# A change to a kernel

A Trainium2 kernel in raw Bass. Each change is traced through the code before it is run; then its result is given, and at the end why.

## The inputs

From the reference program:

~~~python
D_MODEL = 2048
BATCH = 1
SEQ = 256
DEPTH = 1
CHUNK = 64
N_MEM = 256
N_BRANCH = 3
D_CONV = D_MODEL // 2
CONV_WIDTH = 31
ATTN_HEAD_DIM = 64
D_ATTN = D_MODEL // 2
N_ATTN_HEADS = D_ATTN // ATTN_HEAD_DIM
LEFT_CHUNKS = 8
BAND = LEFT_CHUNKS + 1
MAX_REL = 256
N_MEM_HEADS = 4
D_MEM = D_MODEL // 2
MEM_HEAD_DIM = D_MEM // N_MEM_HEADS
D_FF = ((8 * D_MODEL // 3 + 255) // 256) * 256
FFN_CONV_WIDTH = 3
D_IN = 2 * D_CONV + 3 * D_ATTN + D_MEM + N_BRANCH * D_MODEL
SPLITS = (2 * D_CONV, 2 * D_CONV + 3 * D_ATTN, 2 * D_CONV + 3 * D_ATTN + D_MEM)
EPS = 1e-6
NEG_INF = -1e30
HEAD_DIM = 64
N_MIXERS = 4
HEADS_PER_MIXER = 8
GROUP_WIDTH = HEADS_PER_MIXER * HEAD_DIM
MIX_WIDTH = N_MIXERS * GROUP_WIDTH
N_HEADS_TOTAL = N_MIXERS * HEADS_PER_MIXER
SCALE = HEAD_DIM ** -0.5
REL_BUCKETS = 32
REL_MAX_DIST = 2048
DILATED_CONFIGS = ((128, 1), (512, 4), (2048, 16))
SWA_WINDOW = 128
SWA_KV_HEADS = 2
MOBA_BLOCK = 256
MOBA_TOPK = 3
NSA_KV_HEADS = 2
NSA_CMP_BLOCK = 32
def setup_inputs(seed=0):
    out = dict(first_inputs(seed))
    for name, value in second_inputs(seed + 1).items():
        if name != "x":
            out[name + "_2"] = value
    return out
def setup_inputs(seed=0):
    import zlib
    import numpy as np
    out = dict(_drawn_inputs(seed))
    spreads = {}
    factors = {'mem_norm_g': 7.987,
     'gate_b': 2.787,
     'conv_b': 2.804,
     'conv_ln_b': 5.496,
     'rel_bias': 4.691,
     'ffn_conv_b': 2.709,
     'norm1_g_2': 8.0,
     'norm2_g_2': 3.362,
     'nsa_pe_k_2': 8.0,
     'nsa_cmp_w1_k_2': 2.932,
     'nsa_cmp_w2_k_2': 2.779,
     'sinks_2': 64.0,
     'mix_norm_g_2': 8.0,
     'final_g_2': 7.968}
    for name, (base, spread) in spreads.items():
        noise = np.random.default_rng([zlib.crc32(name.encode()), seed]).standard_normal(out[name].shape)
        drawn = base * np.exp(spread * noise) if base else spread * noise
        out[name] = __import__('jax').numpy.asarray(drawn.astype(out[name].dtype))
    for name, factor in factors.items():
        out[name] = (out[name] * factor).astype(out[name].dtype)
    return out
~~~

## The kernel

This version passes the check below. Parts that the changes do not touch are left out, as marked.

~~~python
from contextlib import ExitStack, contextmanager
import numpy as np
import concourse.bass as bass
from concourse import mybir
F32 = mybir.dt.float32
F32R = mybir.dt.float32r
U32 = mybir.dt.uint32
ALU = mybir.AluOpType
ACT = mybir.ActivationFunctionType
AX = mybir.AxisListType
P = 128
S = 256
D = 2048
DC = D // P
# ... lines 15 to 21 left out
NE = 16
EPS = 1e-6
NEG = -1e30
NCMP = (S - 32) // 16 + 1
RAW = 4
SPL = 4
AHEAD = SPL - 1
POOLC = 75
SCRATCH = 2048
POOL_AT = SCRATCH + 128
# ... lines 32 to 44 stand in the diff
OWN = owners()
NT = len(OWN)
BASE = {}
_at = 0
for _name, _n, _ in PHASES:
    BASE[_name] = _at
    _at += _n
EXPERTS = [(0, 0)]
# ... lines 53 to 66 left out
PCOL = {}
# ... lines 68 to 71 left out
NPAR = _at
# ... lines 73 to 79 left out
    def count(self):
        return self.plus(self.k + 1, self.n)
# ... lines 82 to 103 left out
def wait(eng, sem, value):
    if not isinstance(value, int) or value > 0:
        eng.wait_ge(sem, value)
# ... lines 107 to 113 left out
        out.append(dict(kind="sink", q=4 + h // 2, half=h % 2, k=8, v=9, row=8 + g, head=g))
# ... lines 115 to 117 left out
        out.append(dict(kind="causal", k=10, v=10, gate=3 * g + 1, part=0, **base))
        out.append(dict(kind="causal", k=11, v=11, gate=3 * g + 2, part=1, **base))
        out.append(dict(kind="cmp", k=None, v=None, gate=3 * g, part=2, **base))
    for h in range(8):
        out.append(dict(kind="causal", q=h // 2, half=h % 2, k=h // 2, v=h // 2, row=h))
    for h in range(8):
        out.append(dict(kind="causal", q=8 + h // 2, half=h % 2, k=4 + h // 2, v=4 + h // 2, row=16 + h))
    return out
SECOND_UNITS = second_units()
# ... lines 127 to 134 stand in the diff
        out += [("rows", Q2 + q + c, 0.125) for c in range(4)] + [("rows", K2 + 4 * m + c, 1.0) for c in range(4)]
        out += [("quad", V2 + 4 * m, c) for c in range(4)]
    return out + [("out", m, c) for m in "bdac" for c in range(4)]
SECOND = second_tiles()
def second_slots():
    out, at = [], 0
    for kind, _, c in SECOND:
        out.append(at)
        at = at if kind == "quad" and c < 3 else 1 - at
    return out
SLOT2 = second_slots()
# ... lines 146 to 164 stand in the diff
def bias_dmas(unit):
    return {"mem": 0, "cmp": 0, "local": 4}.get(unit["kind"], 2)
def bias_total(u):
    return sum(bias_dmas(x) for x in ALL_UNITS[u % 2:u + 1:2])
NORMS = [("mem", 16), ("x", 16), ("lnmean", 8), ("lnvar", 8), ("ffn", 16), ("final", 16),
         ("norm1", 16), ("mixb", 4), ("mixd", 4), ("mixa", 4), ("mixc", 4), ("norm2", 16), ("final2", 16)]
NORM_AT = {n: k for k, (n, _) in enumerate(NORMS)}
# ... lines 172 to 185 left out
def split_end(name):
    return sum(SPLIT_AT[name])
ADA_FIRST = 6
ADA_EACH = 9
# ... lines 190 to 196 stand in the diff
        def ps(name, shape):
            return ctx.enter_context(nc.psum_tensor(name, shape, F32))
# ... lines 199 to 205 left out
        w_hi = sb("w_hi", [P, SPL, 2048], F32R)
        w_lo = sb("w_lo", [P, SPL, 2048], F32R)
        a_hi = sb("a_hi", [P, DC, S], F32R)
        a_lo = sb("a_lo", [P, DC, S], F32R)
        h_hi = sb("h_hi", [P, 4, S], F32R)
        h_lo = sb("h_lo", [P, 4, S], F32R)
        par = sb("par", [P, NPAR])
        ones = sb("ones", [P, P])
        ident = sb("ident", [P, P])
# ... lines 215 to 224 left out
        psT = ps("psT", [P, 2, 1024])
        psY = ps("psY", [P, 4, 512])
        psS = psY[:, 0:2, :]
        psP = psY[:, 2, :]
        psO = psY[:, 3, :]
        psN = psO[:, 0:S]
        psF = psT[:, 0, 0:S]
        psM = psO[:, S:2 * S]
        landed = [sem(f"tile_landed{s}") for s in range(RAW)]
# ... lines 234 to 248 stand in the diff
                 "first_out", "mean_sums", "cmp_sums"]
        W = {n: sem(n) for n in names}
        bias_landed = [sem(f"bias_landed{i}") for i in range(2)]
        ada_landed = [sem(f"ada_landed{i}") for i in range(3)]
        def pc(name, j=None, n=1):
            at, width = PCOL[name]
# ... lines 255 to 257 left out
        def chunks(a, n):
            return pool[:, a:a + n, :]
        def flat(a, n):
            return pool[:, a:a + n, :].rearrange("p c s -> p (c s)")
# ... lines 262 to 264 left out
        SQ = 64
# ... lines 266 to 268 left out
        H = 32
# ... lines 270 to 276 stand in the diff
        XT = 0
        GDRAW, RRAW = 60, 60
# ... lines 279 to 289 left out
        sinks, esink = col(8), col(8)
        gd = col(48)
# ... lines 292 to 295 left out
        rb, grp = col(NE), col(NE)
        aff = col(2 * NE)
        w8, m8, g8 = col(8), col(16), col(16)
        score, emask, picked = col(2 * NE), col(2 * NE), col(2 * NE)
        pair, gi2, one_hot, gid, best = col(8), col(2), col(8), col(4), col(4)
# ... lines 301 to 303 left out
        c_x, c_u, c_g = col(2 * NCMP), col(2 * NCMP), col(2 * NCMP)
        block = ctx.enter_context(nc.Block())
        @block.sync
        def _(sp):
# ... lines 308 to 366 left out
                ffn_loads(Tile(f0 + 12, i, 12), i, None)
# ... lines 368 to 374 stand in the diff
            sp.wait_ge(W["group_ids"], 1)
# ... lines 376 to 381 left out
                    sp.dma_start(raw[:, t.k % RAW, :], tiles[group[s] * 48 + (BASE["moe"] + 12 * j + 4 * part + k)])\
# ... lines 383 to 394 left out
        def _(act):
# ... lines 396 to 423 left out
            def token_major(name, dest):
                for s in range(2):
                    t = Tile(BASE[name] + 4 * s)
                    for k in range(4):
                        split(t + k + AHEAD)
                    token_sums(t, s, dest + 4 * s)
            def others(name, n):
# ... lines 431 to 443 stand in the diff
                act.wait_ge(W["variance_ready"], NORM_AT[name] + 1)
                nc.scalar.activation(var[:, :], var[:, :], ACT.Sqrt).then_inc(W["std_ready"], 1)
            def norm(name, src, sq=SQ, after=None, first_tiles=False):
                squares(name, src, sq, after)
                if first_tiles:
                    for k in range(AHEAD):
                        split(Tile(k))
                std(name)
# ... lines 452 to 494 left out
            norm("mem", MEMX, first_tiles=True)
# ... lines 496 to 599 left out
            def mix_hi(m):
                name, q = "mix" + m, Q2 + MIX_Q[m]
                if m == "d":
                    act.wait_ge(used, BASE["wout"])
                for c in range(4):
# ... lines 605 to 610 stand in the diff
                    split(t + AHEAD)
                for m in "bdac":
                    if n == MIX_STEP[m] + 1:
# ... lines 614 to 644 stand in the diff
                nc.scalar.activation(flat(XT + 2 * n, 2), psT[:, n % 4 // 2, 512 * (n % 2):512 * (n % 2) + 512], ACT.Copy)\
# ... lines 646 to 709 left out
        def _(pe):
# ... lines 711 to 714 left out
            def three(ps_out, w, x_hi, x_lo, k, first, last):
                slot = w.k % SPL
                wh, wl = w_hi[:, slot, k * P:k * P + P], w_lo[:, slot, k * P:k * P + P]
                nc.tensor.matmul(ps_out, wh, x_hi, start=first, stop=False)
                nc.tensor.matmul(ps_out, wh, x_lo, start=False, stop=False)
                return nc.tensor.matmul(ps_out, wl, x_hi, start=False, stop=last)
            def chunk_split(name, k):
                if name:
                    pe.wait_ge(W["act_lo_ready"], SPLIT_AT[name][0] + k + 1)
# ... lines 724 to 729 left out
            def token_major(t):
                begin(t)
                slot = t.k % SPL
                for tt in range(2):
                    dst = psT[:, t.k % 2, tt * P:tt * P + P]
                    for k in range(DC):
                        xh, xl = a_hi[:, k, tt * P:tt * P + P], a_lo[:, k, tt * P:tt * P + P]
                        wh, wl = w_hi[:, slot, k * P:k * P + P], w_lo[:, slot, k * P:k * P + P]
                        nc.tensor.matmul(dst, xh, wh, start=k == 0, stop=False)
                        nc.tensor.matmul(dst, xh, wl, start=False, stop=False)
                        last = nc.tensor.matmul(dst, xl, wh, start=False, stop=k == DC - 1)
                last.then_inc(used, 1)
# ... lines 742 to 783 left out
            def norm(name, sq=SQ, into=psN):
                n = dict(NORMS)[name]
                wait(pe, W["variance_ready"], NORM_AT[name])
                for g in range(n // 4):
                    at = SQ_AT[name] + g
                    pe.wait_ge(W["squares_ready"], at + 1)
                    for c in range(4):
                        last = nc.tensor.matmul(into, ones[:, :], pool[:, sq + 4 * (at % 2) + c, :],
                                                start=g == 0 and c == 0, stop=g == n // 4 - 1 and c == 3)
                    last.then_inc(W["sums_part"], 1)
            def outs_before(units, u):
                return sum(x.get("part") in (None, 2) for x in units[:u])
# ... lines 796 to 902 left out
            pe.wait_ge(L["tables"], 48)
            nc.tensor.matmul(psP[0:32, :], flat(Q2, 1)[0:32, 0:32], flat(Q2 + 1, 2)[0:32, :], start=True, stop=True)\
                .then_inc(W["bias_rows"], 1)
# ... lines 906 to 932 stand in the diff
                    nc.tensor.matmul(psP[:, 0:2 * NCMP], flat(28, 1)[:, 0:P], c_g, start=True, stop=True)\
                        .then_inc(W["cmp_out"], 1)
                    return
                pe.wait_ge(W["cmp_ready"], 1)
                for j in range(2):
# ... lines 938 to 977 stand in the diff
                pe.wait_ge(W["squares_ready"], SQ_AT[name] + 1)
                for c in range(4):
# ... lines 980 to 1012 stand in the diff
                tt = n // 4
# ... lines 1014 to 1021 left out
            tri = flat(TRI, 1)[:, P:2 * P]
# ... lines 1023 to 1152 left out
        def _(dve):
            step = Tally(W["dve_step"])
            def link(ins):
                dve.wait_ge(step.sem, step.add(ins))
# ... lines 1157 to 1177 left out
            def act_lo(name, src, dst, bias=None):
                for c in range(SPLIT_AT[name][1]):
                    dve.wait_ge(W["act_hi_ready"], SPLIT_AT[name][0] + c + 1)
                    nc.vector.scalar_tensor_tensor(a_lo[:, dst + c, :], one(name, src, c),
                                                   zero if bias is None else bias[:, c:c + 1],
                                                   a_hi[:, dst + c, :].bitcast(F32), ALU.add, ALU.subtract)\
# ... lines 1184 to 1202 stand in the diff
                        wait(dve, W["probs_transposed"], at + u - 3)
                        if bias_dmas(unit):
                            dve.wait_ge(bias_landed[slot], 16 * bias_total(at + u))
                        for qt in range(2):
                            w = {"mem": S, "cmp": NCMP}.get(unit["kind"], S if qt else P)
                            j = 2 * ((at + u) % 4) + qt
                            src = psS[:, slot, qt * S:qt * S + w]
                            if unit["kind"] == "mem":
                                link(nc.vector.reduce_max(mx[:, j:j + 1], src, AX.X))
                            else:
                                add = cm_add[:, qt * NCMP:qt * NCMP + NCMP] if unit["kind"] == "cmp" else \
# ... lines 1214 to 1217 left out
                        if unit["kind"] == "sink":
                            h = unit["head"]
                            for qt in range(2):
                                j = 2 * ((at + u) % 4) + qt
                                ins = nc.vector.tensor_tensor(mx[:, j:j + 1], mx[:, j:j + 1], sinks[:, h:h + 1], ALU.max)
# ... lines 1223 to 1225 left out
                    if 1 <= u < n + 1:
# ... lines 1227 to 1241 left out
                        if "gate" in unit:
                            link(ins)
                            for qt in range(2):
                                g = 24 * qt + unit["gate"]
# ... lines 1246 to 1251 stand in the diff
            nc.vector.memset(w8, -3.0e38).then_inc(W["ones_set"], 1)
            dve.wait_ge(W["ones_set"], 3)
            dve.wait_ge(L["par"], 16)
# ... lines 1255 to 1281 left out
            with dve.Fori(0, 4) as i:
                with step.loop(i, 2 * TAPS - 2, 4):
                    for k in range(12):
                        lo(Tile(BASE["gates"] + k, i, 12) + AHEAD)
                        for j, tap in taps[len(taps) * k // 12:len(taps) * (k + 1) // 12]:
# ... lines 1287 to 1295 left out
                            ins = nc.vector.scalar_tensor_tensor(dst, src, w, dst, ALU.mult, ALU.add)
# ... lines 1297 to 1305 left out
            nc.vector.tensor_scalar(rstd[:, :], psN, 1.0 / HALF, None, ALU.mult).then_inc(W["variance_ready"], 1)
# ... lines 1307 to 1320 left out
                        nc.vector.tensor_tensor(g, psT[:, t.k % 2, 0:2 * S], g, ALU.mult).then_inc(emptied["D"], 1)
# ... lines 1322 to 1340 left out
                    nc.vector.tensor_tensor(h, psT[:, t.k % 2, 0:S], h, ALU.add).then_inc(emptied["D"], 1)
# ... lines 1342 to 1374 left out
                nc.vector.tensor_tensor(a, psT[:, (t + k).k % 2, :], a, ALU.add).then_inc(emptied["D"], 1)
# ... lines 1376 to 1419 left out
            dve.wait_ge(W["gd_hi"], 1)
            hl = h_lo[:, :, :].rearrange("p c s -> p (c s)")
            hh = h_hi[:, :, :].rearrange("p c s -> p (c s)").bitcast(F32)
# ... lines 1423 to 1443 stand in the diff
            def gelu_out(r):
                dve.wait_ge(W["cmp_tanh"], r + 1)
                link(nc.vector.scalar_tensor_tensor(c_g, c_u, 1.0, c_x, ALU.add, ALU.mult))
                nc.vector.tensor_scalar(c_g, c_g, 0.5, None, ALU.mult).then_inc(W["cmp_gelu"], 1)
            def cmp_ready(r):
                dve.wait_ge(W["cmp_out"], r + 1)
# ... lines 1450 to 1475 left out
            for n, (kind, what, x) in enumerate(SECOND):
# ... lines 1477 to 1482 left out
                for m in "bdac":
                    if n == MIX_STEP[m] + 1:
# ... lines 1485 to 1490 stand in the diff
                        h = pool[:, H + c, :]
                        ins = nc.vector.scalar_tensor_tensor(h, psT[:, SLOT2[n], c % 4 * S:c % 4 * S + S],
                                                             mod[:, 32 + c:33 + c], h, ALU.mult, ALU.add)
                    ins.then_inc(emptied["D"], 1)
# ... lines 1495 to 1523 stand in the diff
                return x.unsqueeze(2).to_broadcast([P, 2, n])
# ... lines 1525 to 1552 left out
            nc.vector.tensor_copy(gid_u[:, :], gid).then_inc(W["group_ids"], 1)
# ... lines 1554 to 1644 left out
        def _(pl):
            def attend(units, at, scratch):
                for u, unit in enumerate(units):
                    pl.wait_ge(W["recip_ready"], at + u + 1)
                    for qt in range(2):
                        w = {"mem": S, "cmp": NCMP}.get(unit["kind"], S if qt else P)
                        j = 2 * ((at + u) % 4) + qt
                        p = pool[:, scratch[0] + j, 0:w]
                        last = nc.gpsimd.tensor_scalar(p, p, rden[:, j:j + 1], 1.0, ALU.mult, ALU.mult)
                    last.then_inc(W["probs_ready"], 1)
# ... lines 1655 to 1673 left out
            pl.dma_start(flat(Q2, 1)[0:32, 0:32], tab_d).then_inc(L["tables"], 16)
            pl.dma_start(flat(Q2 + 1, 2)[0:32, :], onehot_d).then_inc(L["tables"], 16)
            pl.dma_start(flat(Q2 + 3, 2)[0:32, :], maskrow_d).then_inc(L["tables"], 16)
            pl.wait_ge(W["hidden_lo"], G1)
            pl.dma_start(flat(28, 1)[:, 0:64], w2_d[0]).then_inc(L["cmp"], 16)
            pl.dma_start(flat(28, 1)[:, 64:P], w2_d[0]).then_inc(L["cmp"], 16)
# ... lines 1680 to 1693 stand in the diff
            pl.dma_start(flat(TRI, 1), tri_d).then_inc(L["router"], 16)
# ... lines 1695 to 1701 stand in the diff
                  / np.float32(np.log(2048 / 16)) * np.float32(16)).astype(np.int32)
# ... lines 1703 to 1714 left out
    grp = np.tile(np.concatenate([np.arange(NE) // 4, np.arange(NE)]), (P, 1))
# ... lines 1716 to 1719 left out
def layout(a):
# ... lines 1721 to 1724 left out
    def cut(w, kc, nc_):
        k, n = w.shape
        t = w.reshape(k // (kc * P), kc, P, n // (nc_ * P), nc_, P)
        return t.transpose(3, 0, 2, 4, 1, 5).reshape(-1, P, 2048)
    def token_major(w):
        return np.concatenate([w[:, n:n + 512].reshape(4, 4, P, 512).transpose(0, 2, 1, 3).reshape(4, P, 2048)
                               for n in range(0, w.shape[1], 512)])
# ... lines 1732 to 1738 left out
        return np.stack([a_, b_], axis=1).reshape(-1, P, 2048)
# ... lines 1740 to 1753 left out
    two = a["w_in_2"][0]
    o = np.cumsum([0, 512, 512, 512, 512, 128, 128, 512, 512, 512, 512, 128, 128, 128, 128, 128, 128, 24])
    part = [two[:, o[n]:o[n + 1]] for n in range(17)]
    def heads(w):
        return w.reshape(D, 8, 64)[:, KV_ORDER].reshape(D, 512)
    def rows(w):
        w = w.reshape(4, 8, 64, -1).copy()
# ... lines 1761 to 1768 stand in the diff
    out = dict()
    out["tiles"] = np.concatenate(
# ... lines 1771 to 1777 stand in the diff
    out["ada_tiles"] = a["ada_w_2"][0].T.reshape(96, P, 2048)
# ... lines 1779 to 1790 left out
    out["sinks"] = a["sinks_2"][0]
# ... lines 1792 to 1800 stand in the diff
    return out
# ... lines 1802 to 1816 left out
~~~

## The check

Each version is built for the chip and then run in the instruction-level simulator with its race detector on. The run must end, and the outputs must be finite and agree with the reference within bounds. A version can fail by a data race, a semaphore race, a deadlock, NaN or inf, wrong values, a read of memory that it has not written, or a refusal by the build. The simulator fills memory that was never written with NaN and refuses most reads of bytes that still belong to an earlier tile. The race detector takes semaphore waits and drains, with what follows from them, as order. Queue order serves between TensorE's matmuls and transposes, except in the row-tile case below; on another engine it does not order a compute instruction's write after an earlier compute instruction's read, whatever the distance. It also counts as data races, when nothing orders them, two engines on one PSUM bank and 32-partition quadrant, reads included; two matmuls from different row tiles of one tiling mode into one bank and quadrant; and two Pool instructions in which different Q7 cores both read or both write the same 16 partitions, the cores being counted from each operand's start partition. A wait on an engine's compute instruction covers its earlier compute instructions. Most reads of SBUF or PSUM bytes last written under another tensor's name are refused, padding included.

## Change 1, to the kernel above

~~~diff
--- before.py
+++ after.py
@@ -32,13 +32,13 @@
 PHASES = [("km", HC, "A"), ("vm", HC, "A"), ("qm", HC, "A"), ("q", HC, "A"), ("k", HC, "A"),
           ("v", HC, "A"), ("glu", 2 * HC, "A"), ("gates", 3 * DC, "A"), ("ya", HC, "D"),
           ("ym", HC, "D"), ("yc", HC, "D"), ("wo", DC, "D"), ("ffn", 12 * G1, None),
-          ("two", 40, "A"), ("wout", DC, "D"),
+          ("two", 42, "AAADAD" + "A" * 36), ("wout", DC, "D"),
           ("moe", 12 * NE, "-")]
 def owners():
     own = ""
     for _, n, who in PHASES:
         if who:
-            own += who * n
+            own += who if len(who) == n else who * n
         else:
             own += "A" * 8 + "AAAADDDDAAAA" * (n // 12 - 1) + "DDDD"
     return own
@@ -127,8 +127,9 @@
 N_UNITS = len(SECOND_UNITS)
 Q2, K2, V2 = 0, 16, 48
 def second_tiles():
-    out = [("rows", K2 + 9, 1.0), ("rows", V2 + 8, 1.0)]
-    out += [("rows", Q2 + 4 + c, 0.125) for c in range(4)] + [("rows", K2 + 8, 1.0), ("tokens", V2 + 9, 1.0)]
+    out = [("rows", K2 + 9, 1.0), ("rows", V2 + 8, 1.0), ("rows", Q2 + 4, 0.125), ("cmp", 0, 0),
+           ("rows", Q2 + 5, 0.125), ("cmp", 1, 0), ("rows", Q2 + 6, 0.125), ("rows", Q2 + 7, 0.125),
+           ("rows", K2 + 8, 1.0), ("tokens", V2 + 9, 1.0)]
     out += [("rows", Q2 + 12 + c, 0.125) for c in range(4)]
     out += [("rows", K2 + 10, 1.0), ("rows", K2 + 11, 1.0), ("tokens", V2 + 10, 1.0), ("tokens", V2 + 11, 1.0)]
     for m, q in ((0, 0), (1, 8)):
@@ -146,19 +147,19 @@
 def slot_before(n):
     own = [m for m in range(n) if SLOT2[m] == SLOT2[n]]
     return own[-1] if own else None
-def tick_step(u):
+def tick_half(u):
     if u < 8:
-        return 8 + u
+        return 2 * (10 + u) + 1
     if u < 32:
-        return 16 + (u - 8) * 2 // 3
+        return 37 + (u - 8) * 4 // 3
     if u < 40:
-        return 32 + (u - 32) * 3 // 4
+        return 69 + (u - 32) * 4 // 3
     if u < N_UNITS:
-        return 40 + (u - 40) * 3 // 4
-    return 46 + (u - N_UNITS) // 2
-def ticks_at(n, end):
-    return [u for u in range(end) if tick_step(u) == n]
-MIX_STEP = {"b": 36, "d": 40, "a": 44, "c": 48}
+        return 84 + (u - 40) * 4 // 3
+    return 94 + u - N_UNITS
+def ticks_at(n, half, end):
+    return [u for u in range(end) if tick_half(u) == 2 * n + half]
+MIX_STEP = {"b": 38, "d": 41, "a": 44, "c": 48}
 MIX_OUT = {"b": 28, "d": 36, "a": 44, "c": 52}
 MIX_Q = {"a": 0, "b": 4, "c": 8, "d": 12}
 ALL_UNITS = MEM_UNITS + LOCAL_UNITS + SECOND_UNITS
@@ -190,7 +191,7 @@
 def ada_place(k):
     return None if k % 4 == 3 else k - k // 4
 def build(nc, tiles, ada_tiles, x_d, mem_d, params_d, crow_d, rel_rev, onehot_d, maskrow_d, ident_d,
-          cmpmask_d, tab_d, sinks_d, rbias_d, router_d, gd_d, w1_d, w2_d, pe_d, grp_d, tri_d, out, fbias_d):
+          cmpmask_d, tab_d, sinks_d, rbias_d, router_d, gd_d, w2_d, pe_d, grp_d, tri_d, out, fbias_d):
     with ExitStack() as ctx:
         def sb(name, shape, dt=F32):
             return ctx.enter_context(nc.sbuf_tensor(name, shape, dt))
@@ -234,15 +235,15 @@
         hi_done, lo_done, used = sem("tile_hi_done"), sem("tile_lo_done"), sem("tile_multiplied")
         emptied = {"A": sem("sums_emptied_act"), "D": sem("sums_emptied_dve")}
         L = {n: sem(f"loaded_{n}") for n in
-             ("par", "mem", "x", "x_again", "ident", "tables", "sinks", "w1a", "w1b", "cmp", "gd", "router", "crow")}
+             ("par", "mem", "x", "x_again", "ident", "tables", "sinks", "cmp", "gd", "router", "crow")}
         names = ["ones_set", "squares_ready", "sums_part", "variance_ready", "std_ready", "normed_ready",
                  "act_hi_ready", "act_lo_ready", "scores_ready", "max_ready", "exp_ready", "recip_ready",
                  "probs_ready", "probs_transposed", "probs_copied", "pv_ready", "head_out", "centered",
                  "conv_in", "conv_done", "dve_step", "merged_ready", "taps_done",
                  "silu_done", "pairs_read", "hidden_hi", "hidden_lo", "ada_done", "bias_rows", "bias_rows_copied",
-                 "bias_rows_stored", "gd_hi", "gd_lo", "gd_sums", "gd_ready", "cmp_in", "cmp_hidden",
+                 "bias_rows_stored", "gd_hi", "gd_lo", "gd_sums", "gd_sigmoid", "gd_turned", "gd_ready", "cmp_in", "cmp_hi", "cmp_lo",
                  "cmp_gelu", "cmp_tanh", "cmp_out", "cmp_ready", "cv_silu", "router_hi",
-                 "router_lo", "router_sums", "affinity", "one_hot", "group_counts", "group_ids", "ident_r_set",
+                 "router_lo", "router_sums", "router_sigmoid", "router_turned", "one_hot", "group_counts", "group_ids", "ident_r_set",
                  "tokens_turned", "tokens_copied", "perms_ready", "perms_turned", "rows_ready", "perms_copied",
                  "rows_copied", "gathered", "window_hi", "window_lo", "expert_silu", "expert_hidden",
                  "expert_turned", "expert_down", "group_out", "output_stored", "final_ready", "masks_set", "c_act",
@@ -270,7 +271,7 @@
         ADA, CROW = (0, 8, 62), 52
         US, YS, HF = 20, 25, 48
         PRE = 0
-        W1, KP, SQM = (48, 16), 30, 24
+        KP, SQM, GSIG, RSIG = 30, 24, 62, 63
         SC1, SC2 = (0, 8, 12), (60, 28, 68)
         ROWS = 72
         ES, COMBR, YS2, PERM, PT, TRI = 52, 56, 60, 68, 71, 74
@@ -368,7 +369,7 @@
             ffn_loads(Tile(f0 + 12 * (G1 - 1)), None, G1 - 2)
             for n in range(len(SECOND)):
                 load_tile(Tile(BASE["two"] + n))
-                for u in ticks_at(n - 6, N_UNITS):
+                for u in ticks_at(n - 6, 0, N_UNITS) + ticks_at(n - 6, 1, N_UNITS):
                     if u == 0:
                         sp.wait_ge(W["bias_rows_stored"], 16)
                     load_bias(SECOND_UNITS, u, 20, SC2)
@@ -431,13 +432,15 @@
                 with act.Fori(0, n // 4) as i:
                     for k in range(4):
                         split(Tile(BASE[name] + k, i, 4) + AHEAD)
-            def squares(name, src, sq=SQ, after=None):
+            def squares(name, src, sq=SQ, after=None, added=None):
                 n = dict(NORMS)[name]
                 for g in range(n // 4):
                     at = SQ_AT[name] + g
                     wait(act, W["sums_part"], at - 1)
                     if after:
                         act.wait_ge(W[after[0]], after[1] + 4 * g + 4)
+                    if added is not None:
+                        act.wait_ge(emptied["D"], added + g)
                     nc.scalar.activation(chunks(sq + 4 * (at % 2), 4), (cv[:, 4 * g:4 * g + 4, :] if name == "lnvar" else chunks(src + 4 * g, 4)),
                                          ACT.Square).then_inc(W["squares_ready"], 1)
             def std(name):
@@ -605,6 +608,11 @@
                     act.wait_ge(W["normed_ready"], PRE_AT[name] + c + 1)
                     dst = h_hi[:, c, :] if m == "b" else a_hi[:, 4 * "dac".index(m) + c, :]
                     nc.scalar.activation(dst, pool[:, q + c, :], ACT.Copy).then_inc(W["act_hi_ready"], 1)
+            def cmp_hi(r):
+                act.wait_ge(W["cmp_in"], r + 1)
+                if r:
+                    act.wait_ge(used, BASE["two"] + 4)
+                nc.scalar.activation(hflat[:, 512:992], flat(KP, 2)[:, 0:480], ACT.Copy).then_inc(W["cmp_hi"], 1)
             for n, (kind, dest, x) in enumerate(SECOND):
                 t = Tile(BASE["two"] + n)
                 if t.k + AHEAD < BASE["moe"]:
@@ -614,31 +622,35 @@
                         std("mix" + m)
                     if n == MIX_STEP[m] + 2:
                         mix_hi(m)
+                if n in (2, 4):
+                    cmp_hi(n // 4)
+                if n in (4, 6):
+                    act.wait_ge(W["cmp_gelu"], 1 if n == 4 else 3)
+                    nc.scalar.activation(c_u, c_u, ACT.Tanh, scale=float(np.sqrt(2 / np.pi)))\
+                        .then_inc(W["cmp_tanh"], 1)
+                if n == 8:
+                    act.wait_ge(W["gd_sums"], 1)
+                    nc.scalar.activation(pool[0:24, GSIG, :], psO[0:24, 0:S], ACT.Sigmoid).then_inc(W["gd_sigmoid"], 1)
+                attend(SECOND_UNITS, 20, SC2, ticks_at(n, 0, N_UNITS + 3))
                 if kind in ("rows", "tokens"):
                     act.wait_ge(used, t.count())
                     nc.scalar.activation(pool[:, dest, :], psT[:, SLOT2[n], 0:S], ACT.Copy, scale=x)\
                         .then_inc(emptied["A"], 1)
                 elif kind == "quad" and x == 3:
                     token_sums(t + -3, SLOT2[n], dest)
-                if n in (4, 6):
-                    act.wait_ge(W["cmp_gelu"], 1 if n == 4 else 3)
-                    nc.scalar.activation(c_u, c_u, ACT.Tanh, scale=float(np.sqrt(2 / np.pi)))\
-                        .then_inc(W["cmp_tanh"], 1)
-                if n == 7:
-                    act.wait_ge(W["gd_sums"], 1)
-                    nc.scalar.activation(gd, psO[:, 0:48], ACT.Sigmoid).then_inc(W["gd_ready"], 1)
-                attend(SECOND_UNITS, 20, SC2, ticks_at(n, N_UNITS + 3))
+                attend(SECOND_UNITS, 20, SC2, ticks_at(n, 1, N_UNITS + 3))
                 for m in "bdac":
                     if n == MIX_STEP[m]:
                         mix_squares(m)
-            act.wait_ge(emptied["D"], OWN[:BASE["moe"]].count("D"))
-            norm("norm2", H)
+            act.wait_ge(L["router"], 32)
+            act.wait_ge(used, BASE["moe"] - 12)
+            nc.scalar.activation(hflat[:, 0:256], flat(RRAW, 1)[:, 0:256], ACT.Copy).then_inc(W["router_hi"], 1)
+            squares("norm2", H, added=OWN[:BASE["moe"] - 3].count("D"))
+            std("norm2")
             act.wait_ge(used, BASE["moe"])
             hi("norm2", PRE, 0, bias=mod[:, 48:64], pre="norm2")
-            act.wait_ge(L["router"], 32)
-            nc.scalar.activation(hflat[:, 0:256], flat(RRAW, 1)[:, 0:256], ACT.Copy).then_inc(W["router_hi"], 1)
             act.wait_ge(W["router_sums"], 1)
-            nc.scalar.activation(aff, psO[:, 0:32], ACT.Sigmoid).then_inc(W["affinity"], 1)
+            nc.scalar.activation(pool[0:NE, RSIG, :], psO[0:NE, 0:S], ACT.Sigmoid).then_inc(W["router_sigmoid"], 1)
             nc.scalar.activation(ident_r[:, :], ident[:, :], ACT.Copy).then_inc(W["ident_r_set"], 1)
             for n in range(8):
                 act.wait_ge(W["tokens_turned"], n + 1)
@@ -906,27 +918,19 @@
             norm("norm1", US)
             hh = h_hi[:, :, :].rearrange("p c s -> p (c s)")
             hl = h_lo[:, :, :].rearrange("p c s -> p (c s)")
-            def narrow(n):
+            def narrow(n, fresh=None):
+                for k in range(DC):
+                    chunk_split(fresh, k)
+                    wh, wl = hh[:, k * n:k * n + n], hl[:, k * n:k * n + n]
+                    nc.tensor.matmul(psO[0:n, 0:S], wh, a_hi[:, k, :], start=k == 0, stop=False)
+                    nc.tensor.matmul(psO[0:n, 0:S], wh, a_lo[:, k, :], start=False, stop=False)
+                    last = nc.tensor.matmul(psO[0:n, 0:S], wl, a_hi[:, k, :], start=False, stop=k == DC - 1)
+                return last
+            def narrow_turned(n, src):
                 for tt in range(2):
-                    for k in range(DC):
-                        xh, xl = a_hi[:, k, tt * P:tt * P + P], a_lo[:, k, tt * P:tt * P + P]
-                        dst = psO[:, tt * n:tt * n + n]
-                        nc.tensor.matmul(dst, xh, hh[:, k * n:k * n + n], start=k == 0, stop=False)
-                        nc.tensor.matmul(dst, xh, hl[:, k * n:k * n + n], start=False, stop=False)
-                        last = nc.tensor.matmul(dst, xl, hh[:, k * n:k * n + n], start=False, stop=k == DC - 1)
+                    last = nc.tensor.transpose(psO[:, S + tt * n:S + tt * n + n], pool[0:n, src, tt * P:tt * P + P],
+                                               ident[0:n, 0:n])
                 return last
-            def cmp_hidden(r, part):
-                if part == 0:
-                    pe.wait_ge(W["cmp_in"], r + 1)
-                    wait(pe, W["cmp_sums"], r)
-                pe.wait_ge(L["w1b" if part else "w1a"], 32 * (r + 1))
-                for j in range(2):
-                    for i in range(16):
-                        last = nc.tensor.matmul(psS[:, j, 0:NCMP], flat(W1[part], 8)[64 * j:64 * j + 64, i * P:i * P + P],
-                                                flat(KP, 2)[64 * j:64 * j + 64,
-                                                            (16 * part + i) * NCMP:(16 * part + i + 1) * NCMP],
-                                                start=part == 0 and i == 0, stop=part == 1 and i == 15)
-                last.then_inc(W["cmp_hidden"], 1)
             def cmp_out(r):
                 pe.wait_ge(W["cmp_gelu"], 2 * r + 2)
                 if r == 0:
@@ -938,40 +942,53 @@
                     last = nc.tensor.matmul(psP[0:NCMP, 64 * j:64 * j + 64], c_g[:, NCMP * j:NCMP * j + NCMP],
                                             flat(28, 1)[:, P:P + 64], start=True, stop=True)
                 last.then_inc(W["cmp_out"], 1)
-            def second_tile(n):
+            def second_half(n, half):
                 kind, what, x = SECOND[n]
                 t = Tile(BASE["two"] + n)
                 slot = SLOT2[n]
-                pe.wait_ge(lo_done, t.count())
-                before = slot_before(n)
-                if before is not None and not (kind == "quad" and x):
-                    who = "D" if SECOND[before][0] == "out" else "A"
-                    pe.wait_ge(emptied[who], OWN[:BASE["two"] + before + 1].count(who))
+                if half == 0:
+                    pe.wait_ge(lo_done, t.count())
+                    before = slot_before(n)
+                    if before is not None and not (kind == "quad" and x):
+                        who = OWN[BASE["two"] + before]
+                        pe.wait_ge(emptied[who], OWN[:BASE["two"] + before + 1].count(who))
                 if kind == "rows":
-                    for k in range(DC):
+                    for k in range(8 * half, 8 * half + 8):
                         chunk_split("norm1" if n == 0 else None, k)
                         last = three(psT[:, slot, 0:S], t, a_hi[:, k, :], a_lo[:, k, :], k, k == 0, k == DC - 1)
+                elif kind == "cmp":
+                    pe.wait_ge(W["cmp_lo"], what + 1)
+                    for k in range(8 * half, 8 * half + 8):
+                        at = 512 + 2 * NCMP * k
+                        last = three(psT[:, slot, 0:2 * NCMP], t, hh[:, at:at + 2 * NCMP], hl[:, at:at + 2 * NCMP],
+                                     k, k == 0, k == DC - 1)
                 elif kind == "out":
                     pe.wait_ge(W["act_lo_ready"], split_end("mix" + what))
-                    for c in range(4):
+                    for c in (2 * half, 2 * half + 1):
                         for k in range(4):
                             at = 4 * "dac".index(what) + k if what != "b" else k
                             xh, xl = (h_hi, h_lo) if what == "b" else (a_hi, a_lo)
                             last = three(psT[:, slot, c * S:c * S + S], t, xh[:, at, :], xl[:, at, :],
                                          4 * c + k, k == 0, k == 3)
                 else:
-                    for tt in range(2):
-                        for k in range(DC if kind == "tokens" else 4):
-                            if kind == "tokens":
-                                dst, kk, at, width = psT[:, slot, tt * P:tt * P + P], k, k * P, P
-                            else:
-                                dst, kk, at, width = psT[:, slot, tt * 512:tt * 512 + 512], 4 * x + k, 512 * k, 512
-                            xh, xl = a_hi[:, kk, tt * P:tt * P + P], a_lo[:, kk, tt * P:tt * P + P]
-                            wh, wl = w_hi[:, t.k % SPL, at:at + width], w_lo[:, t.k % SPL, at:at + width]
-                            nc.tensor.matmul(dst, xh, wh, start=kk == 0, stop=False)
-                            nc.tensor.matmul(dst, xh, wl, start=False, stop=False)
-                            last = nc.tensor.matmul(dst, xl, wh, start=False, stop=kk == DC - 1)
-                last.then_inc(used, 1)
+                    tt = half
+                    for k in range(DC if kind == "tokens" else 4):
+                        if kind == "tokens":
+                            dst, kk, at, width = psT[:, slot, tt * P:tt * P + P], k, k * P, P
+                        else:
+                            dst, kk, at, width = psT[:, slot, tt * 512:tt * 512 + 512], 4 * x + k, 512 * k, 512
+                        xh, xl = a_hi[:, kk, tt * P:tt * P + P], a_lo[:, kk, tt * P:tt * P + P]
+                        wh, wl = w_hi[:, t.k % SPL, at:at + width], w_lo[:, t.k % SPL, at:at + width]
+                        nc.tensor.matmul(dst, xh, wh, start=kk == 0, stop=False)
+                        nc.tensor.matmul(dst, xh, wl, start=False, stop=False)
+                        last = nc.tensor.matmul(dst, xl, wh, start=False, stop=kk == DC - 1)
+                if half:
+                    last.then_inc(used, 1)
+            def second_ticks(n, half):
+                for u in ticks_at(n, half, N_UNITS + 4):
+                    if u in (0, 8, 32, 40):
+                        pe.wait_ge(emptied["A"], OWN[:BASE["two"] + {0: 10, 8: 18, 32: 30, 40: 42}[u]].count("A"))
+                    attend(SECOND_UNITS, 20, SC2, Q2, K2, V2, 20, [u])
             def mix_sums(m):
                 name = "mix" + m
                 pe.wait_ge(W["variance_ready"], NORM_AT[name])
@@ -980,33 +997,30 @@
                     last = nc.tensor.matmul(psM, ones[:, :], pool[:, SQM + c, :], start=c == 0, stop=c == 3)
                 last.then_inc(W["sums_part"], 1)
             for n in range(len(SECOND)):
-                second_tile(n)
-                if n in (1, 2):
-                    cmp_hidden(0, n - 1)
-                if n == 5:
-                    cmp_out(0)
-                if n in (4, 5):
-                    cmp_hidden(1, n - 4)
-                if n == 6:
+                second_half(n, 0)
+                second_ticks(n, 0)
+                second_half(n, 1)
+                second_ticks(n, 1)
+                if n in (5, 7):
+                    cmp_out(n // 7)
+                if n == 7:
                     pe.wait_ge(W["gd_lo"], 1)
                     pe.wait_ge(W["variance_ready"], NORM_AT["norm1"] + 1)
                     narrow(24).then_inc(W["gd_sums"], 1)
-                if n == 7:
-                    cmp_out(1)
+                if n == 9:
+                    pe.wait_ge(W["gd_sigmoid"], 1)
+                    narrow_turned(24, GSIG).then_inc(W["gd_turned"], 1)
                     pe.wait_ge(W["gd_ready"], 1)
                     pe.wait_ge(W["cmp_ready"], 2)
-                for u in ticks_at(n, N_UNITS + 4):
-                    if u in (0, 8, 32, 40):
-                        pe.wait_ge(emptied["A"], OWN[:BASE["two"] + {0: 8, 8: 16, 32: 28, 40: 40}[u]].count("A"))
-                    attend(SECOND_UNITS, 20, SC2, Q2, K2, V2, 20, [u])
                 for m in "bdac":
                     if n == MIX_STEP[m]:
                         mix_sums(m)
             norm("norm2")
-            pe.wait_ge(W["act_lo_ready"], split_end("norm2"))
             pe.wait_ge(W["router_lo"], 1)
             pe.wait_ge(W["variance_ready"], NORM_AT["norm2"] + 1)
-            narrow(NE).then_inc(W["router_sums"], 1)
+            narrow(NE, "norm2").then_inc(W["router_sums"], 1)
+            pe.wait_ge(W["router_sigmoid"], 1)
+            narrow_turned(NE, RSIG).then_inc(W["router_turned"], 1)
             pe.wait_ge(W["ident_r_set"], 1)
             for n in range(8):
                 wait(pe, W["tokens_copied"], n - 3)
@@ -1184,19 +1198,7 @@
                         .then_inc(W["act_lo_ready"], 1)
             def attend(units, at, scratch, q0, ticks=None):
                 n = len(units)
-                for u in range(n + 5) if ticks is None else ticks:
-                    if u >= 5:
-                        v = u - 5
-                        unit = units[v]
-                        if unit.get("part") in (None, 2):
-                            dve.wait_ge(W["pv_ready"], at + v + 1)
-                            if unit["kind"] == "mem":
-                                ins = nc.vector.tensor_copy(chunks(q0 + unit["q"], 2).rearrange("p c s -> p (c s)"),
-                                                            psO[:, :])
-                            else:
-                                r = 64 * unit["half"]
-                                ins = nc.vector.tensor_copy(pool[r:r + 64, q0 + unit["q"], :], psO[r:r + 64, 0:S])
-                            ins.then_inc(W["head_out"], 1)
+                for u in range(n + 4) if ticks is None else ticks:
                     if u < n:
                         unit, slot = units[u], (at + u) % 2
                         dve.wait_ge(W["scores_ready"], at + u + 1)
@@ -1246,6 +1248,18 @@
                                 ins = nc.vector.tensor_tensor(rden[:, j + qt:j + qt + 1], rden[:, j + qt:j + qt + 1],
                                                               gd[:, g:g + 1], ALU.mult)
                         ins.then_inc(W["recip_ready"], 1)
+                    if u >= 4:
+                        v = u - 4
+                        unit = units[v]
+                        if unit.get("part") in (None, 2):
+                            dve.wait_ge(W["pv_ready"], at + v + 1)
+                            if unit["kind"] == "mem":
+                                ins = nc.vector.tensor_copy(chunks(q0 + unit["q"], 2).rearrange("p c s -> p (c s)"),
+                                                            psO[:, :])
+                            else:
+                                r = 64 * unit["half"]
+                                ins = nc.vector.tensor_copy(pool[r:r + 64, q0 + unit["q"], :], psO[r:r + 64, 0:S])
+                            ins.then_inc(W["head_out"], 1)
             nc.vector.memset(ones[:, :], 1.0).then_inc(W["ones_set"], 1)
             nc.vector.memset(zero, 0.0).then_inc(W["ones_set"], 1)
             nc.vector.memset(g8, -3.0e38)
@@ -1423,21 +1437,29 @@
             nc.vector.tensor_tensor(hl[:, 0:384], flat(GDRAW, 2)[:, 0:384], hh[:, 0:384], ALU.subtract)\
                 .then_inc(W["gd_lo"], 1)
             def cmp_in(r):
-                wait(dve, W["cmp_hidden"], 2 * r)
-                src = pool[:, V2 + 8 if r else K2 + 9, :].rearrange("p (m b) -> p b m", b=16)
-                pe_r = flat(29, 1)[:, 32 * r:32 * r + 32]
-                for a in range(2):
-                    ins = nc.vector.tensor_tensor(
-                        flat(KP, 2)[:, 16 * a * NCMP:16 * (a + 1) * NCMP].rearrange("p (b m) -> p b m", b=16),
-                        src[:, :, a:a + NCMP], pe_r[:, 16 * a:16 * a + 16].unsqueeze(2).to_broadcast([P, 16, NCMP]),
-                        ALU.add)
+                wait(dve, W["cmp_lo"], r)
+                src = pool[:, V2 + 8 if r else K2 + 9, :]
+                into = flat(KP, 2)[:, 0:480].rearrange("p (c n) -> p c n", c=DC)
+                for j in range(2):
+                    rows = src[64 * j:64 * j + 64, :].rearrange("p (m c q) -> p q c m", c=8, q=2)
+                    for q in range(2):
+                        for a in range(2):
+                            pe_r = flat(29, 1)[64 * j:64 * j + 64, 32 * r + 16 * a:32 * r + 16 * a + 16]
+                            ins = nc.vector.tensor_tensor(
+                                into[64 * q:64 * q + 64, 8 * a:8 * a + 8, NCMP * j:NCMP * j + NCMP],
+                                rows[:, q, :, a:a + NCMP],
+                                pe_r.rearrange("p (c q) -> p q c", q=2)[:, q, :].unsqueeze(2).to_broadcast([64, 8, NCMP]),
+                                ALU.add)
                 ins.then_inc(W["cmp_in"], 1)
+            def cmp_lo(r):
+                dve.wait_ge(W["cmp_hi"], r + 1)
+                nc.vector.tensor_tensor(hl[:, 512:992], flat(KP, 2)[:, 0:480], hh[:, 512:992], ALU.subtract)\
+                    .then_inc(W["cmp_lo"], 1)
             def gelu_in(r):
-                dve.wait_ge(W["cmp_hidden"], 2 * r + 2)
-                for j in range(2):
-                    ins = nc.vector.tensor_copy(c_x[:, NCMP * j:NCMP * j + NCMP], psS[:, j, 0:NCMP])
-                ins.then_inc(W["cmp_sums"], 1)
-                dve.wait_ge(W["cmp_sums"], r + 1)
+                n = 5 if r else 3
+                dve.wait_ge(used, BASE["two"] + n + 1)
+                nc.vector.tensor_copy(c_x, psT[:, SLOT2[n], 0:2 * NCMP]).then_inc(emptied["D"], 1)
+                dve.wait_ge(emptied["D"], OWN[:BASE["two"] + n + 1].count("D"))
                 link(nc.vector.tensor_tensor(c_u, c_x, c_x, ALU.mult))
                 link(nc.vector.tensor_scalar(c_u, c_u, 0.044715, 1.0, ALU.mult, ALU.add))
                 nc.vector.tensor_tensor(c_u, c_u, c_x, ALU.mult).then_inc(W["cmp_gelu"], 1)
@@ -1485,6 +1507,7 @@
                         mix_normed(m)
                     if n == MIX_STEP[m] + 2:
                         mix_lo(m)
+                attend(SECOND_UNITS, 20, SC2, Q2, ticks_at(n, 0, N_UNITS + 4))
                 if kind == "out":
                     dve.wait_ge(used, t.count())
                     for c in range(4 * x, 4 * x + 4):
@@ -1495,29 +1518,37 @@
                 if n == 1:
                     dve.wait_ge(emptied["A"], OWN[:BASE["two"] + 1].count("A"))
                     cmp_in(0)
+                elif n == 2:
+                    cmp_lo(0)
+                    dve.wait_ge(emptied["A"], OWN[:BASE["two"] + 2].count("A"))
+                    cmp_in(1)
                 elif n == 3:
                     gelu_in(0)
-                    dve.wait_ge(emptied["A"], OWN[:BASE["two"] + 2].count("A"))
-                    cmp_in(1)
                 elif n == 4:
+                    cmp_lo(1)
                     gelu_out(0)
-                elif n == 6:
+                elif n == 5:
                     cmp_ready(0)
                     gelu_in(1)
-                elif n == 7:
+                elif n == 6:
                     gelu_out(1)
+                elif n == 8:
                     cmp_ready(1)
+                elif n == 9:
+                    dve.wait_ge(W["gd_turned"], 1)
+                    nc.vector.tensor_copy(gd, psO[:, S:S + 48]).then_inc(W["gd_ready"], 1)
                     dve.wait_ge(L["sinks"], 16 * SMALL_LOADS)
                     dve.wait_ge(W["gd_ready"], 1)
-                attend(SECOND_UNITS, 20, SC2, Q2, ticks_at(n, N_UNITS + 5))
+                attend(SECOND_UNITS, 20, SC2, Q2, ticks_at(n, 1, N_UNITS + 4))
+            dve.wait_ge(W["router_hi"], 1)
+            nc.vector.tensor_tensor(hl[:, 0:256], flat(RRAW, 1)[:, 0:256], hh[:, 0:256], ALU.subtract)\
+                .then_inc(W["router_lo"], 1)
             dve.wait_ge(emptied["D"], OWN[:BASE["moe"]].count("D"))
             root("norm2", D)
             normed("norm2", H, PRE, scale2)
             act_lo("norm2", PRE, 0, bias=mod[:, 48:64])
-            dve.wait_ge(W["router_hi"], 1)
-            nc.vector.tensor_tensor(hl[:, 0:256], flat(RRAW, 1)[:, 0:256], hh[:, 0:256], ALU.subtract)\
-                .then_inc(W["router_lo"], 1)
-            dve.wait_ge(W["affinity"], 1)
+            dve.wait_ge(W["router_turned"], 1)
+            link(nc.vector.tensor_copy(aff, psO[:, S:S + 2 * NE]))
             def by_tile(x):
                 return x.rearrange("p (t n) -> p t n", t=2)
             def per_tile(x, n):
@@ -1680,14 +1711,6 @@
             pl.dma_start(flat(28, 1)[:, P:P + 64], w2_d[1]).then_inc(L["cmp"], 16)
             for j in range(2):
                 pl.dma_start(flat(29, 1)[64 * j:64 * j + 64, 0:64], pe_d).then_inc(L["cmp"], 16)
-            for n in range(4):
-                if n == 1:
-                    pl.wait_ge(W["act_lo_ready"], split_end("norm1"))
-                if n > 1:
-                    pl.wait_ge(W["cmp_hidden"], n - 1)
-                for j in range(2):
-                    pl.dma_start(flat(W1[n % 2], 8)[64 * j:64 * j + 64, :], w1_d[n])\
-                        .then_inc(L["w1b" if n % 2 else "w1a"], 16)
             attend(SECOND_UNITS, 20, SC2)
             pl.wait_ge(W["head_out"], 52)
             pl.dma_start(flat(RRAW, 1)[:, 0:256], router_d).then_inc(L["router"], 16)
@@ -1695,7 +1718,7 @@
             pl.wait_ge(L["router"], 32)
 SMALL_LOADS = 6
 INPUTS = ["tiles", "ada_tiles", "x", "mem", "params", "crow", "rel_rev", "onehot", "maskrow", "ident", "cmpmask",
-          "tab", "sinks", "rbias", "router", "gd", "w1", "w2", "pe", "grp", "tri"]
+          "tab", "sinks", "rbias", "router", "gd", "w2", "pe", "grp", "tri"]
 def bucket(dist):
     dist = np.maximum(dist, 0)
     large = 16 + (np.log(np.maximum(dist, 1).astype(np.float32) / np.float32(16))
@@ -1761,8 +1784,10 @@
         for m in (1, 3):
             w[m] = w[m][KV_ORDER]
         return w.reshape(D, -1)
-    second = np.concatenate([part[10], part[11], heads(part[3]), part[4], part[5], heads(part[9]), part[12], part[14],
-                             part[13], part[15]], axis=1)
+    second = cut(np.concatenate([part[10], part[11], heads(part[3]), part[4], part[5], heads(part[9]), part[12],
+                                 part[14], part[13], part[15]], axis=1), 16, 1)
+    second = np.concatenate([second[0:3], cut(a["nsa_cmp_w1_k_2"][0], 16, 1), second[3:4],
+                             cut(a["nsa_cmp_w1_v_2"][0], 16, 1), second[4:]])
     out_rows = rows(a["w_out_2"][0]).reshape(4, 512, D)[[1, 3, 0, 2]].reshape(D, D)
     eg, eu, ed = a["exp_w_gate_2"][0], a["exp_w_up_2"][0], a["exp_w_down_2"][0]
     experts = [part for e in range(NE) for part in (token_major(eg[e]), token_major(eu[e]), token_major_down(ed[e]))]
@@ -1771,7 +1796,7 @@
         [cut(kv[:, :HALF], 16, 1), token_major(kv[:, HALF:]), qm, q, k, v, pairs(cg, ca), gates, cut(a["w_attn_out"][0], 8, 2), cut(a["w_mem_out"][0], 8, 2),
          cut(a["w_conv_out"][0], 8, 2), cut(a["w_o"][0], 16, 1)]
         + grouped(pairs(up[0:FC], up[FC:]), down(a["w_down"][0]))
-        + [cut(second, 16, 1), cut(np.concatenate([part[0], part[1]], axis=1), 16, 1), token_major(part[2]),
+        + [second, cut(np.concatenate([part[0], part[1]], axis=1), 16, 1), token_major(part[2]),
            cut(np.concatenate([part[6], part[7]], axis=1), 16, 1), token_major(part[8]), down(out_rows)]
         + experts)
     assert out["tiles"].shape == (NT, P, 2048)
@@ -1792,9 +1817,6 @@
     out["rbias"] = a["router_bias_2"]
     out["router"] = a["router_w_2"].reshape(DC, P, NE).transpose(1, 0, 2).reshape(P, -1)
     out["gd"] = part[16].reshape(DC, P, 24).transpose(1, 0, 2).reshape(P, -1)
-    def w1(w):
-        return w[0].reshape(2, 16, 64, P).transpose(0, 2, 1, 3).reshape(2, 64, 2048)
-    out["w1"] = np.concatenate([w1(a["nsa_cmp_w1_k_2"]), w1(a["nsa_cmp_w1_v_2"])])
     out["w2"] = np.concatenate([a["nsa_cmp_w2_k_2"], a["nsa_cmp_w2_v_2"]])
     out["pe"] = np.concatenate([a["nsa_pe_k_2"][0].T, a["nsa_pe_v_2"][0].T], axis=1)
     out.update(constants())
~~~

### Trace

1. Hunks in order.
 - `PHASES`: "two" grows 40 to 42 tiles, owners "AAADAD"+36 A; `owners` accepts a per-tile string.
 - `second_tiles`: two "cmp" tiles at n=3 and 5.
 - `tick_step` becomes `tick_half`; MIX_STEP moves b to 38 and d to 41.
 - `build`: w1_d, the `w1a`/`w1b` semaphores, W1 and `cmp_hidden`/`cmp_sums` uses go; GSIG=62 and RSIG=63 come.
 - SP: bias loads follow both halves.
 - ACT: `squares(added=)`, `cmp_hi`, sigmoids on psO[0:24] and psO[0:16] into pool, router_hi moved earlier.
 - PE: `narrow` now puts the weights stationary, `narrow_turned` transposes into psO[:, S:], `second_half` splits each tile.
 - DVE: `attend` lag 5 to 4 and copy-out last; new `cmp_in`, `cmp_lo`, `gelu_in`; router_lo earlier.
 - Pool: w1 DMAs go. Host: w1 tiles are spliced into "tiles".

2. Counts. `second_tiles` starts with 10 tiles, then 4 rows, 2 rows and 2 tokens (18). Each m adds 4+4+4=12, giving 42, then 16 outs give 58. PHASES has 42 + wout 16 = 58, so they agree. Owner string: n=0,1,2 A, 3 D, 4 A, 5 D. The cmp tiles sit at 3 and 5, so the owners match `gelu_in`, which increments `emptied["D"]`. The host puts second[0:3], then 16·128 rows of w1_k cut to one 2048-wide tile, second[3:4], w1_v, second[4:]. w1 is [2048,128], and `cut(w,16,1)` gives one tile whose column block k is rows 128k..128k+127. Counts close.

3. Do the cmp operands match that layout? Row index is b·64+d, b in 0..31, so chunk k holds b=2k+q at partition 64q+d. `cmp_in` writes partitions 64q.., chunk 8a+c, from token 16(m+a)+2c+q: b=16a+2c+q=2(8a+c)+q. The pe slice `(c q)` picks 16a+2c+q. Head j comes from partitions 64j. NCMP=15, 30 columns per chunk, 16·30=480. Values match.

4. Is the cross-partition DVE write legal? Input src and pe both start at 64j, output at 64q. Two SBUF inputs start in one quadrant; the output starts in another. The Trainium skill's hang condition compares only the inputs. 64 partitions at 0 or 64 fit. `pe_r` rows 64j..64j+63 are loaded for both j by `pe_d`, so they are written. The wait on L["cmp"] is in left-out lines; formerly `cmp_in` read the same flat(29). Shapes: `rows[:, q, :, a:a+15]` is [64,8,15], and the broadcast is [64,8,15]. flat(KP,2) has 512 columns, and 480 fit.

5. h_hi columns 512:992 of 1024: gd uses 0:384 and these do not overlap. `cmp_hi(0)` at n=2 waits cmp_in≥1, which DVE does at n=1 after emptied A counts tile n=0. ACT empties tile 0 at n=0, before n=2. `cmp_in(1)` waits `cmp_lo`≥1 (KP read by DVE itself, and by ACT through cmp_hi before cmp_lo) and tile 1's copy. `cmp_hi(1)` at n=4 waits `used` ≥ BASE+4, so tile 3 is multiplied. `cmp_lo(1)` overwrites hl, ordered after `cmp_hi(1)`, which itself followed that wait. Closed by the transitive chain.

6. Deadlock around the start: PE tile 3 half 0 waits cmp_lo 1. DVE n=2 does cmp_lo(0) after cmp_hi(0), done by ACT at n=2 before its tile 2 emptying; the latter needs PE tile 2, which precedes. DVE's loop does `lo` for tile n+AHEAD presumably each step; no printed cycle. DVE n=3 gelu_in waits used tile 3. ACT n=4 waits cmp_gelu 1 (DVE n=3), having done `cmp_hi(1)` first, which needs cmp_in 2 (DVE n=2) and tile 3. DVE n=4: cmp_lo(1), then gelu_out(0) waits tanh 1, from ACT n=4. PE n=5 waits cmp_lo 2, then cmp_out(0) waits cmp_gelu 2 (after gelu_out(0)). DVE n=5 cmp_ready(0) waits cmp_out 1, then gelu_in(1). ACT n=6 waits cmp_gelu 3, DVE n=6 gelu_out gives 4. PE n=7 cmp_out(1) waits 4. DVE n=8 cmp_ready(1). All flow forward.

7. c_x, c_g reuse: gelu_in(1) writes c_x after gelu_out(0) on the same DVE; cmp_ready(0) waits cmp_out, PE having waited cmp_gelu 2, so DVE's earlier reads are done. c_u is written after ACT's tanh was awaited. These are ordered.

8. PSUM slots. SLOT2 alternates over the non-quad tiles: 0,1,0,1,0,1,.... Tile 5 waits `slot_before`=3, owner D, and counts OWN through 3. Tile 3 waits tile 1, owner A. `who = OWN[...]` for out tiles is D, as wout is "D". psT slot 1024 fp32 is two banks per slot, so cmp columns 0:30 sit in one bank. ACT reads one slot while PE writes the other. Quad token groups use both banks of a slot.

9. Split halves: between half 0 and half 1 other matmuls run in psY banks, while the open accumulation in psT keeps its bits because `first_mm` clears only its own bank. A "tokens" tile has tt=0 at columns 0:128 and tt=1 at 128:256 of one bank; tt=0 is closed before tt=1 starts. "out" splits c pairs. Same result as before.

10. `narrow`: psO[0:24, 0:256], K=128, weights [128,24]; hh columns k·24 match gd's layout 24 per chunk. ACT reads psO[0:24] after gd_sums. Then the transpose goes into psO[:, 256:304], the same bank; PE waits gd_sigmoid, so ACT is finished. DVE copies gd at n=9 after gd_turned. pool chunk 62 holds GSIG: is it live? GDRAW=60 loads two chunks, 60 and 61; SC2=(60,28,68) attend scratch starts at 60 with j up to 7, so 60..67, first used at tick u=0. First tick u=0: tick_half=21, n=10 half 1. GSIG is read at n=9, and PE waits gd_ready after it, so scores of unit 0 follow. ADA=(0,8,62) used chunk 62 earlier, the ada phase being long past by norm1; lines left out. Is the old W1 (48,16) area free? It is dropped.

11. psO and squares: norm1's psN is psO[:,0:S]; the variance wait stands before narrow. cmp_out writes psP, another bank. KP 30..31 and chunk 28,29 sit inside the attend scratch 28..31, as before, used after cmp_ready 2.

12. Attention ticks: u<8 gives halves 21..35, n=10..17, half 1. u=8 gives 37 (n=18 half 1), needing OWN[:BASE+18] i.e. tiles 0..17, rows/tokens but for the cmp tiles 3 and 5. u=32 gives 69 (n=34 half 1), needing tiles below 30. u=40 gives 84 (n=42), needing 42. Tiles 18..29 hold m=0's Q, K, V. u=31: 37+30=67, u=39: 69+9=78. N_UNITS: 8 + 24 + 8 + 8 =48; u=47: 84+9=93; u=48: 94, then to u=51: 97, n=48 half 1. `ticks_at` is monotone with no gaps. PE at n=42 half 0 waits emptied A through tile 41; ACT does tile 41 in its own step 41, closed.

13. Does ACT's order deadlock within a step? ACT at n: ticks half 0, then empty tile, then ticks half 1. PE: half 0 matmuls, ticks half 0, half 1 matmuls, ticks half 1. ACT's half-0 exp needs DVE max, needing scores PE issued in half 0. DVE's half-0 ticks come before its out adds. DVE attend with lag 4: max of u, recip of u-1, head copy of u-4, which needs PE's PV of u-4. PE's ticks run to N_UNITS+4, so PV is at tick v+3 or v+4 (left out). If PE's PV of v were at tick v+4 at the latest, DVE at tick v+4 would meet it after max(u); PE at that tick issues scores first in either order. ACT's ticks run to N_UNITS+3 and the probs copy for v is at v+3. Forward.

14. Mixer steps: group b units are MIX "b" done when? MIX_STEP b=38: DVE's head_out of u=8..31 ends at tick 35, half 69+4=73, n=36. 
 Order is sink (b), NSA (d), a, c. At n=38 PE has reached tick 38, whose PV(35), if its lag is 3, follows the copy of 34, which DVE makes at tick 38. The copy of 35 is at tick 39, half 78, n=39, after `mix_normed("b")` at the head of that step. So `psM` is not written in the psO bank beside a head copy. For d at 41 the last tick is 39, and the copy of 36 falls at n=42. For a at 44 the last is 44, and the copy of 41 falls at n=45. For c, tick 51 is half 97, n=48 itself, before its sums. The PE lag stands in left-out lines.

15. Does moving the head copy last starve PE? DVE then waits `scores_ready` of u before copying u-4. The earlier order also finished tick u before the first copy of tick u+1, so PE's order of scores before PV was already needed. The new copy comes no later than before.

16. Router tail. `router_hi` waits `used` ≥ BASE["moe"]-12, so out tiles of b (n=42..45), the only h_hi readers left, are done. `router_lo` follows it. `squares("norm2", added)`: group g needs tile moe-4+g, and the value is OWN[:moe-3] D-count + g, exactly that. RRAW 60 loads after head_out 52 = 4+16+32. RSIG 63 lies beside SQ 64..71 without overlap. `narrow(NE,"norm2")` waits each a_lo chunk, and variance_ready guards the psN read. The transposed sums give aff in tt-major order, 32 columns, as `aff` expects.

17. Removed waits: the `w1` loads' ordering went with their buffers; `cmp_sums` guarded psS, no longer used here. No orphaned wait is printed.

18. The riskiest access is psM sharing psO's bank with head copies under the new schedule; `if n == MIX_STEP[m] + 1` before the DVE ticks, with the head copy now at lag 4, closes it as far as printed. Second is the h_hi reuse, closed by `act.wait_ge(used, BASE["two"] + 4)`. No fault was found, so a pass is forecast, with doubt over the left-out PE attend.

Verdict before the run: it passes the check (chance of passing: 77 in 100).

### Result

The version failed with a data race.

~~~text
PsumBankConflict: PSUM bank conflict (core 0): PE WRITE(psY) and the earlier DVE READ(psY) both use PSUM bank 7, partitions 0-31, and nothing orders them: the earlier instruction is DVE instruction #1870 and engine PE is only synchronized with DVE instructions through #1868.
Prior Instruction I-22441 : DVE TensorCopy wait:S[pv_ready]>=55 out=[dt.float32@pool_set+256:[[19200, 64], [1, 256]]] in=[dt.float32@psY_set+1536:[[2048, 64], [1, 256]]]  update:S[head_out]++1
Current Instruction I-13241 :  PE Matmult wait:S[squares_ready]>=23 out=[dt.float32@psY_set+1792:[[2048, 128], [1, 256]]] in=[dt.float32@pool_set+6144:[[19200, 128], [1, 256]], dt.float32@ones_set:[[128, 128], [1, 128]]] start_tensor_calc=True stop_tensor_calc=False tile_size=(128, 128) tile_position=(0, 0) 
  Fil
~~~

## Trying a fix

`pv_ready>=55` is 20+34+1, so DVE's read of bank 7 copies unit 34. PE's write at psY+1792 is psM in the same bank, from chunk 24, `SQM`; the message is cut after it. `tick_half(38)` is 77, so step 38 ends with tick 38. PE's range to `N_UNITS + 4` makes its PV lag likely 4: it multiplies unit 34, then runs `mix_sums("b")`. `v = u - 4`, formerly 5, puts the copy in that same tick, awaited by nothing. `mix_sums` must wait for every head multiplied so far; "d", "a" and "c" need it too. The reverse order is likely open as well: `head_out` no longer follows DVE's read of psM, likely at the head of the next step, so the following PV must wait for `variance_ready`.

~~~diff
--- before.py
+++ after.py
@@ -991,4 +991,6 @@
                     attend(SECOND_UNITS, 20, SC2, Q2, K2, V2, 20, [u])
             def mix_sums(m):
+                heads_in = sum(tick_half(u) <= 2 * MIX_STEP[m] + 1 for u in range(N_UNITS + 4)) - 4
+                pe.wait_ge(W["head_out"], 20 + outs_before(SECOND_UNITS, heads_in))
                 name = "mix" + m
                 pe.wait_ge(W["variance_ready"], NORM_AT[name])
@@ -999,4 +1001,7 @@
             for n in range(len(SECOND)):
                 second_half(n, 0)
+                for m in "bdac":
+                    if n == MIX_STEP[m] + 1:
+                        pe.wait_ge(W["variance_ready"], NORM_AT["mix" + m] + 1)
                 second_ticks(n, 0)
                 second_half(n, 1)
~~~

The head waits come to 39, 40, 45 and 52, each reached by DVE within the same step, before it needs the sums. The variance wait stands before the next tick's PV, while DVE and ACT need only the finished previous step. A deadlock would need DVE's left-out head code to depend on that later tick, which is unlikely. Other bank sharing in left-out lines, such as the router tail where DVE now reads psO, is the main remaining doubt. Chance of passing: 77 in 100.

The patched version passed the check.

The pass confirms the `head_out` wait, which cures the reported race; the patched version was not run on a chip. The `variance_ready` wait rests on left-out DVE lines and was not tested alone, so its need is unproven. "each reached by DVE within the same step" is false for `"d"`: head 35's copy, the 40th, comes in step 39, not 41. That `"c"` needs the `head_out` wait too is not borne out: its squares read the chunk that head 47's copy writes, and its sums wait for `squares_ready`. They follow that copy already if the left-out `mix_squares` waits for its input, as it must. No printed line shows another place to mend.

## Why change 1 failed

The rule is the checker's: two engines on one PSUM bank and quadrant need an order, whatever the columns. The Trainium skill's PSUM page agrees: at once they raise `PSUM_COLLISION` and give wrong data. On a chip the result can be wrong whenever the accesses overlap.

Before the change a head's copy stood first in its tick, ahead of the max. Head 33's preceded tick 38's max; head 34's came at tick 39, in step 37. DVE's read of `psM`, likely at the head of that step, waits for the sums, so head 34's copy followed PE's write of the bank. The change put that copy in the step in which PE writes `psM`.

The trace in hindsight. Step 14 went wrong. It had the pair in hand, "the copy of 34, which DVE makes at tick 38", then passed to head 35 and took `psM` to be safe. It leaned on a PV lag of 3, under which PE's PV(35) at tick 38 would follow that copy. The printed PE range, `N_UNITS + 4`, fits a lag of 4, which step 13 left open.

The same step named no wait for head 35's copy before d's sums and skipped head 40 at a's step 44.

Step 15 examined the moved copy only for starvation. Its "no later than before" is true, but it does not settle the bank. The copy now comes before DVE's wait for the sums, and it also stands behind tick 38's max. ACT's exp waits for that max and ACT's squares for PE come after it, so a copy ahead of the max would have been covered.

Step 18 named the right bank, but the line it cites orders head 35, not 34. No step asked whether PE's next PV waits for DVE's `psM` read; the patched version adds a wait there, whose need no run has shown.

To carry over. When a PSUM access is moved, within an engine's tick or by a changed lag, list every other engine's access to that bank and quadrant, other columns included. For each, find the wait that puts one before the other, in either direction. An increment serves if it comes on the first access or on a later instruction of its engine that covers it.
